# A change to a kernel

A Trainium2 kernel in raw Bass. Each change is traced through the code before it is run; then its result is given, and at the end why.

## The inputs

From the reference program:

~~~python
D_MODEL = 1024
BATCH = 1
SEQ = 1024
DEPTH = 1
DEC_BATCH = 8
DEC_SEQ = 8
PAST_LEN = 1024
PAGE_SIZE = 128
N_HEADS = 8
QK_NOPE = 64
QK_ROPE = 32
V_HEAD = 64
Q_RANK = 384
KV_RANK = 256
MLA_WIDTH = N_HEADS * V_HEAD
QK_SCALE = (QK_NOPE + QK_ROPE) ** -0.5
ROPE_BASE = 10000.0
Q_BLOCK = 128
N_GROUPS = 8
GROUP_DIM = 64
GMLP_WIDTH = N_GROUPS * GROUP_DIM
CHUNK = 128
OFF_KV = Q_RANK
OFF_KR = OFF_KV + KV_RANK
OFF_G = OFF_KR + QK_ROPE
IN_COLS = OFF_G + 2 * GMLP_WIDTH
MIX_WIDTH = MLA_WIDTH + GMLP_WIDTH
D_FF = -(-8 * D_MODEL // (3 * 256)) * 256
EPS = 1e-6
kernel_name = "hymba_mla_gmlp_decoder_step"
_drawn_inputs = setup_inputs
def setup_inputs(seed: int = 0) -> dict:
    key = jax.random.key(seed)
    ks = iter(jax.random.split(key, 32))
    f32 = jnp.float32
    def nrm(shape, scale):
        return jax.random.normal(next(ks), shape, f32) * scale
    def gain(shape):
        return 1.0 + 0.05 * jax.random.normal(next(ks), shape, f32)
    n_pages = PAST_LEN // PAGE_SIZE
    n_used = DEC_BATCH * n_pages
    n_pool = n_used + (n_used + 3) // 4
    page_table = jax.random.permutation(next(ks), n_pool)[:n_used].reshape(DEC_BATCH, n_pages).astype(jnp.int32)
    return {
        "x_prompt": nrm((BATCH, SEQ, D_MODEL), 1.0),
        "x_sample": nrm((DEC_BATCH, DEC_SEQ, D_MODEL), 1.0),
        "cache_ckv": nrm((DEPTH, n_pool, PAGE_SIZE, KV_RANK), 1.0),
        "cache_krope": nrm((DEPTH, n_pool, PAGE_SIZE, QK_ROPE), 1.0),
        "page_table": page_table,
        "norm1_g": gain((DEPTH, D_MODEL)),
        "w_in": nrm((DEPTH, D_MODEL, IN_COLS), D_MODEL ** -0.5),
        "q_norm_g": gain((DEPTH, Q_RANK)),
        "w_q_up": nrm((DEPTH, Q_RANK, N_HEADS * (QK_NOPE + QK_ROPE)), Q_RANK ** -0.5),
        "kv_norm_g": gain((DEPTH, KV_RANK)),
        "w_uk": nrm((DEPTH, KV_RANK, N_HEADS, QK_NOPE), KV_RANK ** -0.5),
        "w_uv": nrm((DEPTH, KV_RANK, N_HEADS, V_HEAD), KV_RANK ** -0.5),
        "v_norm_g": gain((DEPTH, GMLP_WIDTH)),
        "v_norm_b": nrm((DEPTH, GMLP_WIDTH), 0.02),
        "w_spatial": nrm((DEPTH, N_GROUPS, CHUNK, CHUNK), CHUNK ** -0.5),
        "b_spatial": 1.0 + nrm((DEPTH, N_GROUPS, CHUNK), 0.1),
        "out_norm_mla_g": gain((DEPTH, MLA_WIDTH)),
        "out_norm_gmlp_g": gain((DEPTH, GMLP_WIDTH)),
        "w_out": nrm((DEPTH, MIX_WIDTH, D_MODEL), MIX_WIDTH ** -0.5),
        "norm2_g": gain((DEPTH, D_MODEL)),
        "w_gate": nrm((DEPTH, D_MODEL, D_FF), D_MODEL ** -0.5),
        "w_up": nrm((DEPTH, D_MODEL, D_FF), D_MODEL ** -0.5),
        "w_down": nrm((DEPTH, D_FF, D_MODEL), D_FF ** -0.5),
        "final_norm_g": gain((D_MODEL,)),
    }
def setup_inputs(seed=0):
    import zlib
    import numpy as np
    out = dict(_drawn_inputs(seed))
    spreads = {}
    factors = {'v_norm_b': 2.873}
    for name, (base, spread) in spreads.items():
        noise = np.random.default_rng([zlib.crc32(name.encode()), seed]).standard_normal(out[name].shape)
        drawn = base * np.exp(spread * noise) if base else spread * noise
        out[name] = __import__('jax').numpy.asarray(drawn.astype(out[name].dtype))
    for name, factor in factors.items():
        out[name] = (out[name] * factor).astype(out[name].dtype)
    return out
~~~

## The kernel

This version passes the check below. Parts that the changes do not touch are left out, as marked.

~~~python
from contextlib import ExitStack
import concourse.bass as bass
from concourse import mybir
F32 = mybir.dt.float32
F32R = mybir.dt.float32r
I32 = mybir.dt.int32
ALU = mybir.AluOpType
ACT = mybir.ActivationFunctionType
AX = mybir.AxisListType
P = 128
D = 1024
SEQ = 1024
NB, TS = 8, 8
NS = NB * TS
T = SEQ + NS
KD = D // P
H = 8
NOPE, ROPE, VH = 64, 32, 64
QK = NOPE + ROPE
QR, KVR = 384, 256
KQ, KC = QR // P, KVR // P
G, GD = 8, 64
GW = G * GD
KG = GW // P
FF = 2816
NF = FF // P
PAGES, PAGE, POOL = 8, 128, 80
EPS = 1e-6
SCALE = QK ** -0.5
CH = [(0, 384), (384, 384), (768, 320)]
NC = len(CH)
CH1 = [(0, 128), (128, 256), (384, 384), (768, 320)]
J_N1 = 0
J_N2 = J_N1 + len(CH1)
J_N3 = J_N2 + 2 * NC
J_N4 = J_N3 + NC
J_N5 = J_N4 + NC
# ... lines 38 to 45 stand in the diff
N_V, N_SP, N_U, N_IN = 0, 4, 5, 9
N_HEAD = N_IN + KQ + KC + 1
N_OUT = N_HEAD + 2 * PAIRS
N_FF = N_OUT + KD
MIXED = [*range(KG, 2 * KG), *range(KG)]
U_SPLITS, U_LOWS = (3, 4, 5, 6), (4, 5, 6, 7)
SUM_LAG = 3
BODY = 6
# ... lines 54 to 70 left out
def build(nc, d):
    ctx = ExitStack()
    with ctx:
        class Region:
            def __init__(self, start, end=None):
                self.start, self.here, self.end = start, start, end
            def put(self, name, shape, dt=F32):
                n = 4
                for s in shape[1:]:
                    n *= s
                t = nc.alloc_sbuf_tensor_at(name, shape, dt, offset=self.here)
                self.here += (n + 31) // 32 * 32
                assert self.end is None or self.here <= self.end, name
                return t
        small = Region((nc.sbuf_base + 63) // 64 * 64)
        ident = small.put("ident", [P, P])
        ones = small.put("ones", [P, P])
# ... lines 88 to 98 stand in the diff
        bs, bs8 = small.put("bs", [P, G]), small.put("bs8", [NS, G])
        pages = small.put("pages", [1, NB * PAGES], I32)
        mhalf = small.put("mhalf", [P, 1])
        stat6, mv = small.put("stat6", [P, 2, 6]), small.put("mv", [P, 2, 2])
        sums = small.put("sums", [P, 3])
# ... lines 104 to 109 stand in the diff
        W0 = C0 + 4 * T * KD + 1024
        R0 = W0 + 4 * 4096
        assert R0 + 2 * 4096 <= nc.sbuf_usable_end, (R0 + 8192, nc.sbuf_usable_end)
        raw = Region(R0).put("raw", [P, 2, 1024])
        reg = Region(W0, R0)
        wH, wL = [None, None], [None, None]
        for s in range(2):
            wH[s], wL[s] = reg.put(f"w{s}H", [P, 1024], F32R), reg.put(f"w{s}L", [P, 1024], F32R)
        reg = Region(W0, R0)
# ... lines 119 to 122 left out
        reg = Region(A0, B0)
        hH, hL = reg.put("hH", [P, KD, T], F32R), reg.put("hL", [P, KD, T], F32R)
        reg = Region(B0, C0)
# ... lines 126 to 134 left out
        reg = Region(C0, W0)
        uwH, uwL = reg.put("uwH", [P, KD, GW], F32R), reg.put("uwL", [P, KD, GW], F32R)
        reg = Region(B0, C0 - 4 * KG * T)
# ... lines 138 to 141 left out
        PT1 = reg.here
        ckv = reg.put("ckv", [P, KC, T])
        uvH = reg.put("uvH", [P, KC, P], F32R)
        reg = Region(C0, W0)
# ... lines 146 to 149 left out
        reg = Region(A0, B0)
        kH, kL = reg.put("kH", [P, 2, SEQ], F32R), reg.put("kL", [P, 2, SEQ], F32R)
        qH, qL = reg.put("qH", [P, 2, SEQ], F32R), reg.put("qL", [P, 2, SEQ], F32R)
        hvH, hvL = reg.put("hvH", [P, 8, P], F32R), reg.put("hvL", [P, 8, P], F32R)
        prob = reg.put("prob", [P, prob_at(8)])
        KR0 = reg.here
# ... lines 156 to 174 stand in the diff
        sqm = reg.put("sqm", [P, KG, 384])
        ukT = Region(R0).put("ukT", [NOPE, H, KVR])
        reg = Region(A0, B0)
        mH, mL = reg.put("mH", [P, 2 * KG, T], F32R), reg.put("mL", [P, 2 * KG, T], F32R)
        sq2 = Region(B0).put("sq2", [P, 3, T])
        x2 = Region(C0, W0).put("x2", [P, KD, T])
        reg = Region(B0, C0)
        h2H, h2L = reg.put("h2H", [P, KD, T], F32R), reg.put("h2L", [P, KD, T], F32R)
        sq3 = Region(B0).put("sq3", [P, 10, 384])
        reg = Region(A0, B0)
# ... lines 185 to 190 left out
        ps = ctx.enter_context(nc.psum_tensor("ps", [P, 8, 512], F32))
# ... lines 192 to 194 left out
        def sem(name):
            return ctx.enter_context(nc.semaphore(name))
        ld_norm1, ld_const, ld_cs, ld_uk, ld_uv = (
            sem(n) for n in ("ld_norm1", "ld_const", "ld_cs", "ld_uk", "ld_uv"))
        ld_x = [sem(f"ld_x{c}") for c in range(len(CH1))]
        ld_x2 = [sem(f"ld_x2_{j}") for j in range(4)]
# ... lines 201 to 208 stand in the diff
        v_ready, v_gelu, v_b1, v_b2, v_ve, v_rv, v_n1, v_n2, v_fin, v_hi, v_lo = (
            sem("v_" + n) for n in ("ready", "gelu", "b1", "b2", "ve", "rv", "n1", "n2", "fin", "hi", "lo"))
        sp_ready, sp_free = sem("sp_ready"), sem("sp_free")
# ... lines 212 to 222 stand in the diff
        t_ready, t_hi, t_free, pv_x, o_free = (sem(n) for n in ("t_ready", "t_hi", "t_free", "pv_x", "o_free"))
        q4_ready, q4_e = sem("q4_ready"), sem("q4_e")
        s4_ready, s4_mk, s4_mx, s4_nm, s4_exp, s4_rc = (
            sem("s4_" + n) for n in ("ready", "mk", "mx", "nm", "exp", "rc"))
        t4_ready, t4_a, t4_b, t4_new, pv4, o4_tok, o4_ready, o4, a4, a4_e = (
            sem(n) for n in ("t4_ready", "t4_a", "t4_b", "t4_new", "pv4", "o4_tok", "o4_ready", "o4", "a4", "a4_e"))
        n3_x = sem("n3_x")
        m_hi, m_lo, w_ready, w_free = sem("m_hi"), sem("m_lo"), sem("w_ready"), sem("w_free")
        n4_sq, n4_added = sem("n4_sq"), sem("n4_added")
        h2_x, h2_hi, h2_lo = sem("h2_x"), sem("h2_hi"), sem("h2_lo")
        gu_ready, f_silu, f_act, f_hi, f_lo, dn_ready, y_free = (
            sem(n) for n in ("gu_ready", "f_silu", "f_act", "f_hi", "f_lo", "dn_ready", "y_free"))
        n5_sq, n5_add, n5_x = sem("n5_sq"), sem("n5_add"), sem("n5_x")
# ... lines 236 to 238 left out
        CONST = 16 * len(const_loads)
# ... lines 240 to 243 left out
        def _(sp_):
            def piece(n, src, width=1024):
                if n >= 2:
                    sp_.wait_ge(split_lo, n - 1)
                sp_.dma_start(raw[:, n % 2, 0:width], src).then_inc(raw_full[n % 2], 16)
# ... lines 249 to 252 left out
            for t, name in ((ident, "ident"), (g1, "g1")):
                sp_.dma_start(t[:, :], d[name]).then_inc(ld_norm1, 16)
# ... lines 255 to 260 left out
            for t, name in const_loads:
                full = tuple(slice(None) for _ in t.shape)
                sp_.dma_start(t[full], d[name]).then_inc(ld_const, 16)
# ... lines 264 to 267 left out
            sp_.wait_ge(v_fin, NT)
            sp_.dma_start(d["v_out"], vs[0:NS, :]).then_inc(out_v, 16)
            sp_.dma_start(cs[:, :], d["cs"]).then_inc(ld_cs, 16)
            for m in range(KQ + KC + 1):
                piece(N_IN + m, d["w_in"][m])
            for p in range(PAIRS):
                piece(N_HEAD + 2 * p, d["w_qk"][p])
                piece(N_HEAD + 2 * p + 1, d["w_uv"][p], KC * P)
                if p == 0:
                    sp_.wait_ge(n2_x, KQ * NC + KC * NC)
# ... lines 278 to 318 stand in the diff
                    j = m - 2
                    sp_.dma_start(x2[:, 2 * j:2 * j + 2, :], d["x"][:, 2 * j:2 * j + 2, :]).then_inc(ld_x2[j], 16)
                piece(N_OUT + m, d["w_out"][m])
            with sp_.Fori(0, NF // 2) as i:
                for j in range(BODY):
                    n = N_FF + j
                    sp_.wait_ge(split_lo, BODY * i + (n - 1))
                    src = d["w_ff"][bass.ds(BODY * i + j, 1), :, :].rearrange("a p n -> (a p) n")
                    sp_.dma_start(raw[:, n % 2, :], src).then_inc(raw_full[n % 2], 16)
            for c, (c0, n) in enumerate(CH):
                for k in (0, KD // 2):
                    half = slice(k, k + KD // 2)
                    sp_.wait_ge(n5_x, KD * c + k + KD // 2)
                    sp_.dma_start(d["y"][:, half, c0:c0 + n], x2[:, half, c0:c0 + n]).then_inc(out_y, 16)
            sp_.wait_ge(out_v, 16)
            sp_.wait_ge(out_ckv, 16)
            sp_.wait_ge(out_kr, 16)
            sp_.wait_ge(out_y, 2 * 16 * NC)
        @block.gpsimd
        def _(pool):
            def split(n, hi, lo, width=1024, turns=0, i=0):
                r = raw[:, n % 2, 0:width]
                pool.wait_ge(raw_full[n % 2], 16 * (n // 2 + 1) + 8 * turns * i)
                if turns:
                    pool.sem_inc(split_seen, 1)
                pool.tensor_scalar(hi, r, 1.0, 0.0, ALU.mult, ALU.add).then_inc(split_hi, 1)
                if lo is not None:
                    pool.wait_ge(split_hi, n + 1 + turns * i)
                    pool.tensor_tensor(lo, r, hi, ALU.subtract).then_inc(split_lo, 1)
            def power(j):
                pool.wait_ge(nm_mean, j + 1)
                pool.tensor_tensor(rt[:, j % 4, :], ms[:, j % 4, :], mhalf[:, :].broadcast_to((P, 3)),
                                   ALU.pow).then_inc(nm_pow, 1)
# ... lines 352 to 415 left out
            def head_pieces(p):
                if p < 2:
                    pool.wait_ge(z_ready, NC * (KQ + KC + 1 if p else KQ + KC))
                else:
                    pool.wait_ge(gen_ready, GEN * (p - 1))
# ... lines 421 to 424 left out
                split(N_HEAD + 2 * p + 1, uvH[:, :, :].rearrange(flat), uvL[:, :, :].rearrange(flat), KC * P)
            def query_lo(p):
                for hh in range(2):
                    for c, (c0, n) in enumerate(CH):
# ... lines 429 to 436 stand in the diff
                    n = P * (qt + 1)
                    row = prob[:, prob_at(qt):prob_at(qt) + n]
                    pool.wait_ge(s_rc, r + 1)
                    pool.tensor_tensor(row, row, rsm[:, r % 4:r % 4 + 1].broadcast_to((P, n)),
                                       ALU.mult).then_inc(s_pn, 1)
# ... lines 442 to 448 stand in the diff
            head_pieces(1)
            normalise(0)
            for u in range(UNITS):
                p = u // 4
                if u % 4 == 3 and u < UNITS - 1:
# ... lines 454 to 467 stand in the diff
                if m >= 3:
                    add_squares(m - 2)
            add_squares(KD - 2)
            def ff_pieces(first, i, after_h2):
# ... lines 472 to 515 left out
        def _(pe):
            def mm3(out, wh, wl, xh, xl, start, stop):
                nc.tensor.matmul(out, wh, xh, start=start, stop=False)
                nc.tensor.matmul(out, wh, xl, start=False, stop=False)
                return nc.tensor.matmul(out, wl, xh, start=False, stop=stop)
# ... lines 521 to 539 left out
            for t in range(NT):
# ... lines 541 to 548 left out
                cols = slice(P * t, P * t + m)
# ... lines 550 to 562 left out
            def spatial():
                pe.wait_ge(split_lo, N_U)
                pe.wait_ge(v_lo, NT - 1)
                for g in range(G):
# ... lines 567 to 572 left out
                    cols = slice(GD * g, GD * g + GD)
# ... lines 574 to 582 left out
            for t in range(NT + 2):
                if t < NT:
# ... lines 585 to 589 left out
                    cols = slice(P * t, P * t + m)
# ... lines 591 to 661 left out
            def values(p):
# ... lines 663 to 666 left out
                pe.wait_ge(split_lo, N_HEAD + 2 * p + 2)
                for j in range(2):
                    for x in range(4):
                        cols = slice(P * (4 * j + x), P * (4 * j + x) + P)
# ... lines 671 to 674 left out
            def score(u, qi):
                p, hh, blk = u // 4, u // 2 % 2, u % 2
                if u % 4 == 0 and qi < 2:
                    pe.wait_ge(gen_free, GEN * (p + 1) - 2 * (1 - qi))
                pe.wait_ge(q_lo, 2 * NC * p + NC * hh + (4 * blk + qi) // 3 + 1)
                if u == 0 and qi == 0:
                    pe.wait_ge(kr_lo, 2)
                    pe.wait_ge(made_r, 2)
                r, qt = 4 * u + qi, 4 * blk + qi
                if r >= 2:
                    pe.wait_ge(s_exp, r - 1)
                q = slice(P * qt, P * qt + P)
# ... lines 687 to 694 stand in the diff
                blk = u % 2
                nk = 4 * (blk + 1)
                def turn(kt):
                    x = tr_count(u) + kt
# ... lines 699 to 731 left out
            def sample_queries():
                pe.wait_ge(ld_uk, 16)
                pe.wait_ge(q_s, H)
                pe.wait_ge(s_exp, 4 * UNITS)
                for r in range(KC):
                    for h in range(H):
                        last = nc.tensor.matmul(ps[:, r, NS * h:NS * h + NS], ukT[:, h, P * r:P * r + P],
                                                qs[0:NOPE, :, h, :], start=True, stop=True)
# ... lines 740 to 772 stand in the diff
                pe.wait_ge(s4_exp, g + 1)
                if g:
                    pe.wait_ge(t4_a, g)
                    pe.wait_ge(t4_b, g)
                else:
                    pe.wait_ge(o_free, UNITS)
# ... lines 779 to 781 left out
                nc.tensor.transpose(ps[0:NS, 3 * (g % 2) + 2, NS:NS + P], sp[:, g % 2, NEW:NEW + NS],
                                    ident[:, :]).then_inc(t4_ready, 1)
            def sample_product(g):
                pe.wait_ge(t4_a, g + 1)
                pe.wait_ge(t4_b, g + 1)
                pe.wait_ge(t4_new, g + 1)
                bank = 3 * (g % 2) + 2
# ... lines 789 to 796 left out
            def sample_latents(g):
                pe.wait_ge(o4_tok, g + 1)
                if g == 3:
                    pe.wait_ge(o4, KC)
                for r in range(KC):
                    last = nc.tensor.transpose(ps[:, g % 3, P * r:P * r + P], otok[:, g, P * r:P * r + P],
                                               ident[:, :])
                last.then_inc(o4_ready, 1)
# ... lines 805 to 820 left out
            sample_product(0)
            sum_squares(J_N3 + 1, 1, sqm, KG, CH[1][1])
            sample_turn(1)
            spread(J_N3, 0, CH[0][1])
# ... lines 825 to 834 stand in the diff
            sample_product(3)
            sample_latents(3)
            pe.wait_ge(o4, KC * DUOS)
            pe.wait_ge(ld_uv, 16)
# ... lines 839 to 853 left out
            for m in range(KD):
                s = m % 2
                pe.wait_ge(split_lo, N_OUT + m + 1)
# ... lines 857 to 932 left out
        def _(act):
            def hi(out, x, scale=1.0):
                return nc.scalar.activation(out, x, ACT.Copy, scale=scale)
# ... lines 936 to 990 left out
            def move(q):
# ... lines 992 to 995 left out
                hi(out, ps[:, q % 4, 0:n]).then_inc(z_free, 1)
# ... lines 997 to 1003 left out
            def hi2(j):
# ... lines 1005 to 1007 left out
                hi(out[:, :, c0:c0 + n], x[:, :, c0:c0 + n]).then_inc(n2_hi, 1)
# ... lines 1009 to 1014 left out
            for q in range(9, 12):
                move(q)
            for q in range(12, 15):
                move(q)
# ... lines 1019 to 1027 stand in the diff
                    act.wait_ge(s_ready, 16 * p)
                if i >= 2:
                    j = 2 * NC * p + i - 2
                    n = CH[(i - 2) % NC][1]
                    if j >= 3:
                        act.wait_ge(q_lo, j - 2)
                        act.wait_ge(q_s, (j - 2) // NC)
                    hi(qt_[0:NOPE, j % 3, 0:n], ps[0:NOPE, i % 4, 0:n]).then_inc(q_nope, 1)
                else:
                    c0 = 512 * i
                    for hh in range(2):
                        hi(kH[0:NOPE, hh, c0:c0 + 512],
                           ps[NOPE * hh:NOPE * hh + NOPE, i % 4, :]).then_inc(gen_hi, 1)
                if i >= 3:
                    query_hi(p, i - 1)
# ... lines 1043 to 1054 stand in the diff
                    hi(hvH[:, 4 * j:4 * j + 4, :].rearrange("p x n -> p (x n)"), ps[:, 4 + j, :]).then_inc(vg_hi, 1)
            def exponential(u, qi):
                r, qt = 4 * u + qi, 4 * (u % 2) + qi
                n, s = P * (qt + 1), r % 4
                act.wait_ge(s_nm, r + 1)
# ... lines 1060 to 1065 left out
            def move_weighed(u):
                p, hh, blk = u // 4, u // 2 % 2, u % 2
                act.wait_ge(pv_x, tr_count(u + 1))
                part = slice(VH * hh, VH * hh + VH)
                hi(aT[part, p, 512 * blk:512 * blk + 512], ps[part, 6 + u % 2, :]).then_inc(o_free, 1)
            def move_turned(u):
                blk = u % 2
                for kt in range(4 * (blk + 1)):
# ... lines 1074 to 1078 left out
                    hi(pTH[:, x % 4, c0:512], ps[:, 4 + x % 2, c0:512]).then_inc(t_hi, 1)
# ... lines 1080 to 1091 left out
            for qi in range(4):
                exponential(0, qi)
            def move_queries():
                act.wait_ge(q4_ready, 1)
                for r in range(KC):
# ... lines 1097 to 1102 stand in the diff
                if u == UNITS - 1:
                    move_queries()
                move_turned(u)
                if u % 4 == 3 and u < UNITS - 1:
                    move_values(p + 1)
            move_weighed(UNITS - 1)
            def sample_exp(g):
                s = g % 2
                act.wait_ge(s4_nm, g + 1)
                if g >= 2:
                    act.wait_ge(t4_ready, g - 1)
                    act.wait_ge(s4_rc, g - 1)
                nc.scalar.activation(sp[:, s, :], psf[:, 1536 * s:1536 * s + NEW + NS], ACT.Exp,
                                     bias=nmx[:, s:s + 1], scale=SCALE,
                                     accum_out=sm[:, s:s + 1]).then_inc(s4_exp, 1)
            def move_sample_turned(g):
                act.wait_ge(t4_ready, g + 1)
                if g:
                    act.wait_ge(pv4, g)
                hi(spT[:, 0:4, :].rearrange("p j n -> p (j n)"), ps[:, 6, :]).then_inc(t4_a, 1)
            def move_sample_product(g):
                act.wait_ge(pv4, g + 1)
                act.wait_ge(s4_rc, g + 1)
                hi(otok[:, g, :], ps[:, 3 * (g % 2) + 2, KVR:2 * KVR],
                   rsm[:, g % 2:g % 2 + 1]).then_inc(o4_tok, 1)
            def squares3(c):
                c0, n = CH[c]
                if c:
                    act.wait_ge(nm_sum, J_N3 + c)
                squares(J_N3 + c, sqm[:, :, 0:n], aT[:, :, c0:c0 + n])
            act.wait_ge(o_free, UNITS)
            squares3(0)
            sample_exp(0)
            move_sample_turned(0)
            sample_exp(1)
            squares3(1)
# ... lines 1139 to 1148 stand in the diff
            squares3(NC - 1)
            for c, (c0, n) in enumerate(CH):
                for k in MIXED:
                    x, gain = (aT, g_mla) if k < KG else (gT, g_gmlp)
                    if c == NC - 1 and k == 0:
                        act.wait_ge(n3_x, NC)
                    hi(mH[:, k, c0:c0 + n], x[:, k % KG, c0:c0 + n],
                       gain[:, k % KG:k % KG + 1]).then_inc(m_hi, 1)
# ... lines 1157 to 1165 left out
            def hi4(c):
                c0, n = CH[c]
                for k in range(KD):
                    j = KD * c + k
                    act.wait_ge(h2_x, j + 1)
                    hi(h2H[:, k, c0:c0 + n], htmp[:, j % 4, 0:n]).then_inc(h2_hi, 1)
# ... lines 1172 to 1199 left out
        def _(dve):
# ... lines 1201 to 1317 left out
            def low2(j):
                c0, n = CH[j % NC]
                x, h, lo = (cq, cqH, cqL) if j < NC else (ckv, ckH, ckL)
# ... lines 1321 to 1327 left out
            def rope_key(c):
                c0, n = CH[c]
                b = (NC * (KQ + KC) + c) % 4
                cols = slice(c0, c0 + n)
                nc.vector.tensor_tensor(kr[NOPE:QK, cols], ps[NOPE:QK, b, 0:n], cs[NOPE:QK, cols],
                                        ALU.mult).then_inc(kr_a, 1)
                if c:
                    dve.wait_ge(kr_ok, c)
                nc.vector.tensor_tensor(qr2[NOPE:QK, 0:n], ps[QK:P, b, 0:n], cs[QK:P, cols],
                                        ALU.mult).then_inc(kr_a, 1)
                dve.wait_ge(kr_a, 2 * c + 2)
                nc.vector.tensor_tensor(kr[NOPE:QK, cols], kr[NOPE:QK, cols], qr2[NOPE:QK, 0:n],
                                        ALU.add).then_inc(kr_ok, 1)
            for j in range(NC, 2 * NC):
                norm2(j)
            dve.wait_ge(ld_cs, 16)
            dve.wait_ge(z_ready, NC * (KQ + KC + 1))
            rope_key(0)
            rope_key(1)
# ... lines 1347 to 1353 stand in the diff
                if i >= 2:
# ... lines 1355 to 1376 stand in the diff
                        dve.wait_ge(gen_hi, 4 * p + 2 * i + hh + 1)
                        ins = nc.vector.tensor_tensor(kL[0:NOPE, hh, c0:c0 + 512],
                                                      ps[NOPE * hh:NOPE * hh + NOPE, i % 4, :],
                                                      kH[0:NOPE, hh, c0:c0 + 512], ALU.subtract)
                    ins.then_inc(gen_free, 1)
            def move_values(p):
                flat = "p x n -> p (x n)"
                for j in range(2):
                    dve.wait_ge(vg_hi, 2 * p + j + 1)
                    nc.vector.tensor_tensor(hvL[:, 4 * j:4 * j + 4, :].rearrange(flat), ps[:, 4 + j, :],
                                            hvH[:, 4 * j:4 * j + 4, :].rearrange(flat),
                                            ALU.subtract).then_inc(vg_free, 1)
            def invert(r):
# ... lines 1390 to 1397 left out
                if qi == 3:
                    qt = 4 * (u % 2) + 3
# ... lines 1400 to 1402 left out
            def maximum(u, qi):
                r, qt = 4 * u + qi, 4 * (u % 2) + qi
# ... lines 1405 to 1442 left out
            def sample_max(g):
                s = g % 2
                new = psf[:, 1536 * s + NEW:1536 * s + NEW + NS]
                dve.wait_ge(s4_ready, g + 1)
                nc.vector.tensor_tensor(new, new, smask[:, g, :], ALU.add).then_inc(s4_mk, 1)
                dve.wait_ge(s4_mk, g + 1)
                nc.vector.tensor_reduce(mx[:, s:s + 1], psf[:, 1536 * s:1536 * s + NEW + NS], AX.X,
                                        ALU.max).then_inc(s4_mx, 1)
                dve.wait_ge(s4_mx, g + 1)
                nc.vector.tensor_scalar(nmx[:, s:s + 1], mx[:, s:s + 1], -SCALE, None,
                                        ALU.mult).then_inc(s4_nm, 1)
            def sample_sum(g):
                s = g % 2
                dve.wait_ge(s4_exp, g + 1)
                if g >= 2:
                    dve.wait_ge(o4_tok, g - 1)
                nc.vector.reciprocal(rsm[:, s:s + 1], sm[:, s:s + 1]).then_inc(s4_rc, 1)
            def move_sample_turned(g):
                dve.wait_ge(t4_ready, g + 1)
                if g:
                    dve.wait_ge(pv4, g)
                nc.vector.tensor_copy(spT[:, 4:8, :].rearrange("p j n -> p (j n)"), ps[:, 7, :]).then_inc(t4_b, 1)
                nc.vector.tensor_copy(spT[0:NS, PAGES, :],
                                      ps[0:NS, 3 * (g % 2) + 2, NS:NS + P]).then_inc(t4_new, 1)
            def move_latents(g):
                dve.wait_ge(o4_ready, g + 1)
                for r in range(KC):
                    out = olat[:, r, :].rearrange("p (h b t) -> p b h t", h=H, b=NB)[:, 2 * g:2 * g + 2, :, :]
                    nc.vector.tensor_copy(out, ps[:, g % 3, P * r:P * r + P].rearrange(
                        "p (b h t) -> p b h t", b=2, h=H)).then_inc(o4, 1)
            dve.wait_ge(s_pn, 3 * UNITS)
            dve.wait_ge(s_pd, UNITS)
            def scale_heads(c, bank):
                c0, n = CH[c]
                dve.wait_ge(nm_spread, J_N3 + c + 1)
                x = aT[:, :, c0:c0 + n]
                nc.vector.tensor_tensor(x, x, ps[:, bank, 0:n].unsqueeze(1).broadcast_to((P, KG, n)),
                                        ALU.mult).then_inc(n3_x, 1)
# ... lines 1481 to 1483 left out
            sample_max(1)
            factors(J_N3, 0, GW, CH[0][1])
            sample_sum(1)
            move_sample_turned(1)
# ... lines 1488 to 1502 stand in the diff
                    x, gain = (aT, g_mla) if k < KG else (gT, g_gmlp)
                    if c == 0 and k == 0:
                        factors(J_N3 + NC - 1, 6, GW, CH[NC - 1][1])
                    if c == NC - 1 and k == 0:
                        scale_heads(NC - 1, 6)
                    dve.wait_ge(m_hi, 2 * KG * c + j + 1)
                    nc.vector.scalar_tensor_tensor(mL[:, k, c0:c0 + n], x[:, k % KG, c0:c0 + n],
                                                   gain[:, k % KG:k % KG + 1], mH[:, k, c0:c0 + n],
                                                   ALU.mult, ALU.subtract).then_inc(m_lo, 1)
            def columns4(c):
                columns(J_N4 + c, 4 + c, D, CH[c][1], picked)
            for m in range(KD):
                dve.wait_ge(ld_x2[m // 2], 16)
                for c, (c0, n) in enumerate(CH):
# ... lines 1517 to 1519 left out
                    nc.vector.tensor_tensor(x, x, ps[:, q % 4, 0:n], ALU.add).then_inc(w_free, 1)
# ... lines 1521 to 1593 left out
def kernel(**inputs):
# ... lines 1595 to 1600 left out
    arr = {"x": x.T.reshape(KD, P, T).transpose(1, 0, 2)}
# ... lines 1602 to 1617 left out
    arr["bs8"] = np.tile(a["b_spatial"][0][:, :TS].T, (NB, 1))
# ... lines 1619 to 1626 left out
    arr["w_uvr"] = a["w_uv"][0].reshape(KC, P, GW).transpose(1, 0, 2)
    pool = a["cache_ckv"].shape[1]
    rec = np.zeros((pool, P, REC), f)
    ckv = a["cache_ckv"][0]
# ... lines 1631 to 1637 stand in the diff
    down = a["w_down"][0].reshape(NF, P, D)
    arr["w_ff"] = np.stack([gate[0::2], up[0::2], gate[1::2], up[1::2], down[0::2], down[1::2]],
                           1).reshape(3 * NF, P, 1024)
    for name, key, k in (("g1", "norm1_g", KD), ("gq", "q_norm_g", KQ), ("gkv", "kv_norm_g", KC),
                         ("g_mla", "out_norm_mla_g", KG), ("g_gmlp", "out_norm_gmlp_g", KG),
                         ("g2", "norm2_g", KD)):
        arr[name] = _by_tile(a[key][0], k)
# ... lines 1645 to 1648 left out
    cs = np.zeros((P, T), f)
    cs[NOPE:QK] = np.tile(np.cos(ang), (2, 1))
# ... lines 1651 to 1676 left out
~~~

## The check

Each version is built for the chip and then run in the instruction-level simulator with its race detector on. The run must end, and the outputs must be finite and agree with the reference within bounds. A version can fail by a data race, a semaphore race, a deadlock, NaN or inf, wrong values, a read of memory that it has not written, or a refusal by the build. The simulator fills memory that was never written with NaN and refuses most reads of bytes that still belong to an earlier tile.

## Change 1, to the kernel above

~~~diff
--- before.py
+++ after.py
@@ -38,8 +38,9 @@
 NT = 9
 PAIRS = H // 2
 UNITS = 4 * PAIRS
-REC = 2 * KVR
-CB = 4
+REC = 2 * KVR + ROPE
+BLOCKS = P // ROPE
+CB = 6
 DUOS = NB // 2
 NEW = PAGES * PAGE
 GEN = 2 * NC + 2
@@ -88,11 +89,7 @@
         cmask, cmaskR = small.put("cmask", [P, P]), small.put("cmaskR", [P, P], F32R)
         identR = small.put("identR", [P, P], F32R)
         smask = small.put("smask", [P, DUOS, NS])
-        qr2 = small.put("qr2", [P, 384])
         diag = small.put("diag", [P, 3, P])
-        rope0 = small.here
-        cs = small.put("cs", [P, T])
-        vgb = Region(rope0).put("vgb", [P, 2, GW])
         g1, gq, gkv = small.put("g1", [P, KD]), small.put("gq", [P, KQ]), small.put("gkv", [P, KC])
         g_mla, g_gmlp = small.put("g_mla", [P, KG]), small.put("g_gmlp", [P, KG])
         g2, gf = small.put("g2", [P, KD]), small.put("gf", [P, KD])
@@ -104,6 +101,10 @@
         ms, rt = small.put("ms", [P, 4, 3]), small.put("rt", [P, 4, 3])
         ve, rv, ssq = (small.put(n, [P, 4]) for n in ("ve", "rv", "ssq"))
         mx, nmx, sm, rsm = (small.put(n, [P, 4]) for n in ("mx", "nmx", "sm", "rsm"))
+        qr2 = small.put("qr2", [P, 384])
+        rope0 = small.here = (small.here + 63) // 64 * 64
+        cs = small.put("cs", [P, T])
+        vgb = Region(rope0).put("vgb", [P, 2, GW])
         A0 = (small.here + 63) // 64 * 64
         B0 = A0 + 8 * T * KD + 1024
         C0 = B0 + 8 * T * KD
@@ -156,19 +157,20 @@
         kr = reg.put("kr", [P, T])
         qt_ = reg.put("qt", [P, 3, 384])
         qs = reg.put("qs", [P, NB, H, TS])
-        reg = Region(A0, KR0)
+        reg = Region(rope0, KR0)
         cp2, cp3 = reg.put("cp2", [P, PAGES, REC]), reg.put("cp3", [P, PAGES, REC])
-        assert reg.here == A0 + 4 * 8 * SEQ
+        assert reg.here <= A0 + 4 * 8 * SEQ
+        cp4 = reg.put("cp4", [P, PAGES, REC])
         sp = reg.put("sprob", [P, 2, NEW + NS])
-        cpr2, cpr3 = reg.put("cpr2", [P, PAGES, PAGE]), reg.put("cpr3", [P, PAGES, PAGE])
         otok = Region(KR0 + 4 * T, B0).put("otok", [P, DUOS, KVR])
-        cpr0, cpr1 = (Region(PT1 + 4 * T * r).put(f"cpr{r}", [P, PAGES, PAGE]) for r in range(KC))
-        cpr = [cpr0, cpr1, cpr2, cpr3]
-        cp1 = Region(C0 + 4 * KG * T, W0).put("cp1", [P, PAGES, REC])
+        qz = [Region(PT1 + 4 * T * r, PT1 + 4 * T * r + 4 * SEQ).put(f"qz{r}", [P, 2, NB, NS]) for r in range(2)]
+        cp1 = Region(C0 + 4 * KG * T, W0 - 1024).put("cp1", [P, PAGES, REC])
+        cp5 = Region(W0 - 1024, R0).put("cp5", [P, PAGES, REC])
         reg = Region(B0, PT0)
-        olat = reg.put("olat", [P, KC, 512])
-        cp = [reg.put("cp0", [P, PAGES, REC]), cp1, cp2, cp3]
+        cp0 = reg.put("cp0", [P, PAGES, REC])
+        cp = [cp0, cp1, cp2, cp3, cp4, cp5]
         qlat, ctok = reg.put("qlat", [P, KC, 512]), reg.put("ctok", [NS, KVR])
+        olat = Region(rope0, A0).put("olat", [P, KC, 512])
         reg = Region(PT0, PT1)
         uvr = reg.put("uvr", [P, KC, GW])
         spT = reg.put("spT", [P, PAGES + 1, P])
@@ -201,8 +203,8 @@
         raw_full = [sem(f"raw_full{s}") for s in range(2)]
         cp_full = [sem(f"cp_full{s}") for s in range(CB)]
         out_v, out_ckv, out_kr, out_y = sem("out_v"), sem("out_ckv"), sem("out_kr"), sem("out_y")
-        made, made_r, sp_masked, split_seen, split_hi, split_lo = (
-            sem(n) for n in ("made", "made_r", "sp_masked", "split_seen", "split_hi", "split_lo"))
+        made, made_r, made_z, sp_masked, split_seen, split_hi, split_lo = (
+            sem(n) for n in ("made", "made_r", "made_z", "sp_masked", "split_seen", "split_hi", "split_lo"))
         nm_sq, nm_sum, nm_pick, nm_column, nm_mean, nm_pow, nm_diag, nm_spread = (
             sem("nm_" + n) for n in ("sq", "sum", "pick", "column", "mean", "pow", "diag", "spread"))
         n1_x, n1_hi, n1_lo = (sem("n1_" + n) for n in ("x", "hi", "lo"))
@@ -212,11 +214,10 @@
         u_ready, u_gelu, u_g, u_sq, u_ve, u_rv, u_gn, u_tr, u_out = (
             sem("u_" + n) for n in ("ready", "gelu", "g", "sq", "ve", "rv", "gn", "tr", "out"))
         z_ready, z_free = sem("z_ready"), sem("z_free")
-        kr_a, kr_ok, kr_hi, kr_lo = sem("kr_a"), sem("kr_ok"), sem("kr_hi"), sem("kr_lo")
+        kr_a, kr_ok, kr_two, kr_hi, kr_lo = (sem("kr_" + n) for n in ("a", "ok", "two", "hi", "lo"))
         n2_x, n2_hi, n2_lo = (sem("n2_" + n) for n in ("x", "hi", "lo"))
         gen_ready, gen_free, gen_hi = sem("gen_ready"), sem("gen_free"), sem("gen_hi")
-        q_nope, q_cos, q_rope, q_hi, q_lo, q_s = (
-            sem("q_" + n) for n in ("nope", "cos", "rope", "hi", "lo", "s"))
+        q_nope, q_hi, q_lo, q_s = (sem("q_" + n) for n in ("nope", "hi", "lo", "s"))
         vg_ready, vg_hi, vg_free = sem("vg_ready"), sem("vg_hi"), sem("vg_free")
         s_ready, s_mx, s_nm, s_exp, s_rc, s_pn, s_pd = (
             sem("s_" + n) for n in ("ready", "mx", "nm", "exp", "rc", "pn", "pd"))
@@ -278,41 +279,37 @@
                     sp_.dma_start(d["ckv_out"], ckv[:, :, :]).then_inc(out_ckv, 16)
                     sp_.wait_ge(kr_ok, NC)
                     sp_.dma_start(d["kr_out"], kr[NOPE:QK, :]).then_inc(out_kr, 16)
-            for m in range(2):
-                piece(N_OUT + m, d["w_out"][m])
             def page_numbers(b):
                 return [sp_.value_load(pages[0:1, b * PAGES + j:b * PAGES + j + 1], min_val=0,
                                        max_val=POOL - 1) for j in range(PAGES)]
-            def fetch(b, numbers, latents=True, ropes=True):
+            def fetch(b, numbers):
                 for j, page in enumerate(numbers):
-                    if latents:
-                        src = d["cache"][bass.ds(page, 1), :, :].rearrange("a p n -> (a p) n")
-                        sp_.dma_start(cp[b % CB][:, j, :], src).then_inc(cp_full[b % CB], 16)
-                    if ropes:
-                        src = d["cache_r"][bass.ds(page, 1), :, :].rearrange("a p n -> (a p) n")
-                        sp_.dma_start(cpr[b % CB][NOPE:QK, j, :], src).then_inc(cp_full[b % CB], 16)
+                    src = d["cache"][bass.ds(page, 1), :, :].rearrange("a p n -> (a p) n")
+                    sp_.dma_start(cp[b % CB][:, j, :], src).then_inc(cp_full[b % CB], 16)
+            sp_.wait_ge(ld_const, CONST)
+            early = range(6)
+            numbers = {b: page_numbers(b) for b in early}
+            sp_.wait_ge(split_lo, N_OUT)
+            sp_.dma_start(ukT[:, :, :], d["w_ukT"]).then_inc(ld_uk, 16)
             sp_.wait_ge(gen_ready, GEN * PAIRS)
-            sp_.wait_ge(ld_const, CONST)
-            fetch(0, page_numbers(0), ropes=False)
-            sp_.wait_ge(split_lo, N_OUT + 2)
-            sp_.dma_start(ukT[:, :, :], d["w_ukT"]).then_inc(ld_uk, 16)
+            fetch(0, numbers[0])
             sp_.wait_ge(vg_ready, 2 * PAIRS)
-            fetch(1, page_numbers(1), ropes=False)
-            sp_.wait_ge(out_ckv, 16)
-            sp_.wait_ge(n2_lo, 2 * NC)
-            for b in range(2):
-                fetch(b, page_numbers(b), latents=False)
+            for b in (1, 5):
+                fetch(b, numbers[b])
             sp_.wait_ge(s_ready, 4 * UNITS)
-            for b in range(2, CB):
-                fetch(b, page_numbers(b), ropes=False)
+            for b in (2, 3):
+                fetch(b, numbers[b])
             sp_.wait_ge(pv_x, tr_count(UNITS))
-            for b in range(2, CB):
-                fetch(b, page_numbers(b), latents=False)
+            fetch(4, numbers[4])
             sp_.dma_start(uvr[:, :, :], d["w_uvr"]).then_inc(ld_uv, 16)
-            for b in range(CB, NB):
-                numbers = page_numbers(b)
-                sp_.wait_ge(pv4, (b - CB) // 2 + 1)
-                fetch(b, numbers)
+            late = {b: page_numbers(b) for b in range(NB) if b not in early}
+            numbers.update(late)
+            sp_.wait_ge(pv4, 1)
+            for b in (6, 7):
+                fetch(b, numbers[b])
+            sp_.wait_ge(q4_ready, 1)
+            for m in range(2):
+                piece(N_OUT + m, d["w_out"][m])
             sp_.wait_ge(m_lo, 2 * KG * NC)
             for m in range(2, KD):
                 if m < 6:
@@ -429,8 +426,8 @@
                         j = 2 * NC * p + NC * hh + c
                         n = min(n, SEQ - c0)
                         pool.wait_ge(q_hi, j + 1)
-                        pool.tensor_tensor(qL[0:QK, hh, c0:c0 + n], qt_[0:QK, j % 3, 0:n],
-                                           qH[0:QK, hh, c0:c0 + n], ALU.subtract).then_inc(q_lo, 1)
+                        pool.tensor_tensor(qL[:, hh, c0:c0 + n], qt_[:, j % 3, 0:n],
+                                           qH[:, hh, c0:c0 + n], ALU.subtract).then_inc(q_lo, 1)
             def normalise(u):
                 for qi in range(3):
                     r, qt = 4 * u + qi, 4 * (u % 2) + qi
@@ -442,7 +439,7 @@
             head_pieces(0)
             pool.wait_ge(split_lo, N_HEAD + 2)
             pool.wait_ge(kr_hi, 2)
-            pool.tensor_tensor(kL[NOPE:QK, 1, :], kr[NOPE:QK, 0:SEQ], kH[NOPE:QK, 1, :],
+            pool.tensor_tensor(kL[NOPE:P, 1, :], kr[NOPE:P, 0:SEQ], kH[NOPE:P, 1, :],
                                ALU.subtract).then_inc(kr_lo, 1)
             pool.wait_ge(kr_lo, 2)
             query_lo(0)
@@ -454,14 +451,19 @@
                     query_lo(p + 1)
                 if u < UNITS - 1:
                     normalise(u + 1)
+                if u == 0:
+                    pool.wait_ge(out_ckv, 16)
+                    pool.wait_ge(n2_lo, 2 * NC)
+                    for z in qz:
+                        pool.memset(z[:, :, :, :], 0.0).then_inc(made_z, 1)
                 if u % 4 == 3 and p + 2 < PAIRS:
                     head_pieces(p + 2)
-                if UNITS - 4 <= u < UNITS - 2:
-                    pool.wait_ge(gen_ready, GEN * PAIRS)
-                    m = u - (UNITS - 4)
-                    split(N_OUT + m, wH[m % 2][:, :], wL[m % 2][:, :])
-            for j in range(NC):
-                power(J_N3 + j)
+            power(J_N3)
+            power(J_N3 + 1)
+            pool.wait_ge(pv4, DUOS - 1)
+            for m in range(2):
+                split(N_OUT + m, wH[m % 2][:, :], wL[m % 2][:, :])
+            power(J_N3 + 2)
             for m in range(2, KD):
                 pool.wait_ge(w_ready, NC * (m - 1))
                 split(N_OUT + m, wH[m % 2][:, :], wL[m % 2][:, :])
@@ -687,8 +689,8 @@
                 for c0 in range(0, P * (qt + 1), 512):
                     n = min(512, P * (qt + 1) - c0)
                     out = ps[:, 2 * (r % 2) + c0 // 512, :]
-                    last = mm3(out[:, 0:n], qH[0:QK, hh, q], qL[0:QK, hh, q], kH[0:QK, hh, c0:c0 + n],
-                               kL[0:QK, hh, c0:c0 + n], True, c0 + n <= P * qt)
+                    last = mm3(out[:, 0:n], qH[:, hh, q], qL[:, hh, q], kH[:, hh, c0:c0 + n],
+                               kL[:, hh, c0:c0 + n], True, c0 + n <= P * qt)
                 last = nc.tensor.matmul(out[:, n - P:n], identR[:, :], cmaskR[:, :], start=False, stop=True)
                 last.then_inc(s_ready, 1)
             def weigh(u):
@@ -740,33 +742,45 @@
                 last.then_inc(q4_ready, 1)
                 for r in range(KC):
                     last = nc.tensor.transpose(ps[0:NS, 2, P * r:P * r + P], ckv[:, r, SEQ:T], ident[:, :])
+                for k in (NOPE, QK):
+                    for j in range(BLOCKS):
+                        last = nc.tensor.matmul(ps[ROPE * j:ROPE * j + ROPE, 3, :], ident[NOPE:P, k:k + ROPE],
+                                                qs[NOPE:P, :, :, :].rearrange("p b h t -> p (b h t)"),
+                                                start=k == NOPE, stop=k == QK)
                 last.then_inc(q4_ready, 1)
             def sample_scores(g):
                 for b in (2 * g, 2 * g + 1):
-                    pe.wait_ge(cp_full[b % CB], 2 * 16 * PAGES * (b // CB + 1))
+                    pe.wait_ge(cp_full[b % CB], 16 * PAGES * (b // CB + 1))
                 if g == 0:
-                    pe.wait_ge(q4_e, 3)
+                    pe.wait_ge(q4_e, 3 + BLOCKS)
                 elif g == 1:
                     pe.wait_ge(t_free, tr_count(UNITS))
                 else:
                     pe.wait_ge(s4_exp, g - 1)
-                    pe.wait_ge(t4_new, g - 1)
+                    pe.wait_ge(o4_tok, g - 1)
                     pe.wait_ge(n3_x, 2)
                 bank = 3 * (g % 2)
-                for r in range(3):
+                for r in range(KC):
                     for part in range(2):
-                        pg = slice(4 * part, 4 * part + 4)
                         for i in range(2):
                             b = 2 * g + i
-                            q = slice(NS * b, NS * b + NS)
-                            w = qlat[:, r, q] if r < 2 else qs[NOPE:QK, b, :, :].rearrange("p h t -> p (h t)")
-                            x = cp[b % CB][:, pg, P * r:P * r + P] if r < 2 else cpr[b % CB][NOPE:QK, pg, :]
+                            nc.tensor.matmul(ps[NS * i:NS * i + NS, bank + part, :].rearrange("p (g n) -> p g n", g=4),
+                                             qlat[:, r, NS * b:NS * b + NS],
+                                             cp[b % CB][:, 4 * part:4 * part + 4, P * r:P * r + P],
+                                             start=r == 0, stop=False)
+                for part in range(2):
+                    for j in range(BLOCKS):
+                        n = slice(ROPE * j, ROPE * j + ROPE)
+                        for i in range(2):
+                            b = 2 * g + i
                             out = ps[NS * i:NS * i + NS, bank + part, :].rearrange("p (g n) -> p g n", g=4)
-                            nc.tensor.matmul(out, w, x, start=r == 0, stop=r == 2)
+                            nc.tensor.matmul(out[:, :, n], qz[j // 2][:, j % 2, b, :],
+                                             cp[b % CB][:, 4 * part:4 * part + 4, 2 * KVR:REC],
+                                             start=False, stop=j == BLOCKS - 1)
                 for r in range(3):
                     w = (qlat[:, r, 2 * NS * g:2 * NS * g + 2 * NS] if r < 2 else
-                         qs[NOPE:QK, 2 * g:2 * g + 2, :, :].rearrange("p b h t -> p (b h t)"))
-                    x = ckv[:, r, SEQ:T] if r < 2 else kr[NOPE:QK, SEQ:T]
+                         qs[NOPE:P, 2 * g:2 * g + 2, :, :].rearrange("p b h t -> p (b h t)"))
+                    x = ckv[:, r, SEQ:T] if r < 2 else kr[NOPE:P, SEQ:T]
                     last = nc.tensor.matmul(ps[:, bank + 2, 0:NS], w, x, start=r == 0, stop=r == 2)
                 last.then_inc(s4_ready, 1)
             def sample_turn(g):
@@ -825,10 +839,10 @@
             sample_product(1)
             spread(J_N3 + 1, 1, CH[1][1])
             sample_scores(2)
+            sample_scores(3)
             sample_turn(2)
+            sample_latents(0)
             sample_product(2)
-            sample_scores(3)
-            sample_latents(0)
             sample_latents(1)
             sample_turn(3)
             sample_latents(2)
@@ -1019,9 +1033,12 @@
                 squares2(q - 12 + NC)
             for j in range(2 * NC):
                 hi2(j)
-            act.wait_ge(kr_ok, NC)
+            for c, (c0, n) in enumerate(CH):
+                act.wait_ge(kr_ok, c + 1)
+                hi(kr[QK:P, c0:c0 + n], kr[NOPE:QK, c0:c0 + n]).then_inc(kr_two, 1)
+            act.wait_ge(kr_two, NC)
             for hh in range(2):
-                hi(kH[NOPE:QK, hh, :], kr[NOPE:QK, 0:SEQ]).then_inc(kr_hi, 1)
+                hi(kH[NOPE:P, hh, :], kr[NOPE:P, 0:SEQ]).then_inc(kr_hi, 1)
             def move_gen(p, i):
                 act.wait_ge(gen_ready, GEN * p + i + 1)
                 if i == 0 and p:
@@ -1043,12 +1060,12 @@
             def query_hi(p, i):
                 j = 2 * NC * p + i - 2
                 hh, (c0, n) = (i - 2) // NC, CH[(i - 2) % NC]
-                act.wait_ge(q_rope, j + 1)
+                act.wait_ge(gen_free, GEN * p + i + 1)
                 n = min(n, SEQ - c0)
-                hi(qH[0:QK, hh, c0:c0 + n], qt_[0:QK, j % 3, 0:n]).then_inc(q_hi, 1)
+                hi(qH[:, hh, c0:c0 + n], qt_[:, j % 3, 0:n]).then_inc(q_hi, 1)
                 if c0 + n == SEQ:
-                    hi(qs[0:QK, :, 2 * p + hh, :],
-                       qt_[0:QK, j % 3, n:n + NS].rearrange("p (b t) -> p b t", b=NB)).then_inc(q_s, 1)
+                    hi(qs[:, :, 2 * p + hh, :],
+                       qt_[:, j % 3, n:n + NS].rearrange("p (b t) -> p b t", b=NB)).then_inc(q_s, 1)
             def move_values(p):
                 for j in range(2):
                     act.wait_ge(vg_ready, 2 * p + j + 1)
@@ -1097,6 +1114,10 @@
                     hi(qlat[:, r, :].rearrange("p (b h t) -> p b h t", b=NB, h=H),
                        ps[:, r, :].rearrange("p (h b t) -> p b h t", b=NB, h=H)).then_inc(q4_e, 1)
                 act.wait_ge(q4_ready, 2)
+                act.wait_ge(made_z, 2)
+                for j in range(BLOCKS):
+                    k = slice(ROPE * j, ROPE * j + ROPE)
+                    hi(qz[j // 2][k, j % 2, :, :].rearrange("p b n -> p (b n)"), ps[k, 3, :]).then_inc(q4_e, 1)
                 hi(ctok[:, :], ps[0:NS, 2, 0:KVR]).then_inc(q4_e, 1)
             for u in range(UNITS):
                 p = u // 4
@@ -1139,10 +1160,12 @@
             move_sample_product(0)
             move_sample_turned(1)
             move_sample_product(1)
-            for g in range(2, DUOS):
-                sample_exp(g)
-                move_sample_turned(g)
-                move_sample_product(g)
+            sample_exp(2)
+            move_sample_turned(2)
+            sample_exp(3)
+            move_sample_product(2)
+            move_sample_turned(3)
+            move_sample_product(3)
             act.wait_ge(a4, 1)
             hi(aT[:, :, SEQ:T], ps[:, 2, 0:KG * NS].rearrange("p (k n) -> p k n", k=KG)).then_inc(a4_e, 1)
             act.wait_ge(a4_e, 1)
@@ -1347,7 +1370,7 @@
             low2(2 * NC - 1)
             rope_key(2)
             dve.wait_ge(kr_hi, 1)
-            nc.vector.tensor_tensor(kL[NOPE:QK, 0, :], kr[NOPE:QK, 0:SEQ], kH[NOPE:QK, 0, :],
+            nc.vector.tensor_tensor(kL[NOPE:P, 0, :], kr[NOPE:P, 0:SEQ], kH[NOPE:P, 0, :],
                                     ALU.subtract).then_inc(kr_lo, 1)
             def move_gen(p, i):
                 dve.wait_ge(gen_ready, GEN * p + i + 1)
@@ -1355,22 +1378,12 @@
                     j = 2 * NC * p + i - 2
                     c0, n = CH[(i - 2) % NC]
                     cols = slice(c0, c0 + n)
-                    x = qt_[NOPE:QK, j % 3, 0:n]
                     if j >= 3:
                         dve.wait_ge(q_lo, j - 2)
                         dve.wait_ge(q_s, (j - 2) // NC)
-                    nc.vector.tensor_tensor(x, ps[NOPE:QK, i % 4, 0:n], cs[NOPE:QK, cols],
-                                            ALU.mult).then_inc(q_cos, 1)
                     dve.wait_ge(q_nope, j + 1)
-                    if j:
-                        dve.wait_ge(q_rope, j)
-                    else:
-                        dve.wait_ge(kr_ok, NC)
-                    nc.vector.tensor_tensor(qr2[NOPE:QK, 0:n], ps[QK:P, i % 4, 0:n], cs[QK:P, cols],
+                    nc.vector.tensor_tensor(qt_[NOPE:P, j % 3, 0:n], ps[NOPE:P, i % 4, 0:n], cs[NOPE:P, cols],
                                             ALU.mult).then_inc(gen_free, 1)
-                    dve.wait_ge(gen_free, GEN * p + i + 1)
-                    dve.wait_ge(q_cos, j + 1)
-                    nc.vector.tensor_tensor(x, x, qr2[NOPE:QK, 0:n], ALU.add).then_inc(q_rope, 1)
                 else:
                     c0 = 512 * i
                     for hh in range(2):
@@ -1488,15 +1501,16 @@
             scale_heads(0, 0)
             factors(J_N3 + 1, 1, GW, CH[1][1])
             scale_heads(1, 1)
-            for g in range(2, DUOS):
-                sample_max(g)
-                sample_sum(g)
-                if g == DUOS - 1:
-                    move_latents(0)
-                    move_latents(1)
-                move_sample_turned(g)
-            for g in range(2, DUOS):
-                move_latents(g)
+            sample_max(2)
+            sample_sum(2)
+            sample_max(3)
+            move_sample_turned(2)
+            move_latents(0)
+            sample_sum(3)
+            move_latents(1)
+            move_sample_turned(3)
+            move_latents(2)
+            move_latents(3)
             dve.wait_ge(a4, 1)
             for c, (c0, n) in enumerate(CH):
                 for j, k in enumerate(MIXED):
@@ -1631,7 +1645,8 @@
     rec[:, :, 0:KVR] = ckv.transpose(0, 2, 1).reshape(pool, KC, P, PAGE).transpose(0, 2, 1, 3).reshape(pool, P, KVR)
     rec[:, :, KVR:2 * KVR] = ckv
     arr["cache"] = rec
-    arr["cache_r"] = a["cache_krope"][0].transpose(0, 2, 1)
+    rec[:, :, 2 * KVR:REC] = a["cache_krope"][0].reshape(pool, BLOCKS, ROPE, ROPE).transpose(0, 1, 3, 2).reshape(
+        pool, P, ROPE)
     arr["pages"] = a["page_table"].reshape(1, NB * PAGES)
     arr["w_out"] = _pieces(a["w_out"][0], 2 * KG)
     gate, up = _pieces(a["w_gate"][0], KD), _pieces(a["w_up"][0], KD)
~~~

### Trace

1. Hunks in order.
- REC becomes 512+32 = 544, BLOCKS = 4 and CB = 6.
- `qr2`, `cs` and `vgb` move to the end of `small`.
- `cp2`, `cp3`, `cp4` and `sprob` are placed from `rope0`. `qz` replaces `cpr` over `ckv`. `cp0` and `olat` move, `cp1` grows with REC, and `cp5` is new.
- Semaphores `made_z` and `kr_two` are new. `q_cos` and `q_rope` go.
- SP: page numbers load early, fetch order is new, and the first two `w_out` pieces come later.
- Pool: `qL` and `kL` cover 128 rows, `qz` gets a memset, and the `w_out` splits wait on `pv4`.
- PE: K = 128 scores, folding matmuls into bank 3, four rope blocks per part, and `sample_scores(3)` earlier.
- ACT: `kr` is doubled, `qz` filled, tail reordered. DVE: one rope multiply, tail reordered. Host: the rope part is packed into `rec`.

2. Space. `small` entries are multiples of 32, and 4*T = 4352 = 68*64. Rounding before or after `cs` gives the same A0, so growth is zero. One record buffer is 8*544*4 = 17408 bytes. `cp2` and `cp3` end at A0-4352+34816 = A0+30464, which is ≤ A0+32768. `cp4` ends at A0+47872 and `sprob` (8704) at A0+56576. KR0 = A0+32768+8192+18432 = A0+59392. They fit.

3. `cp1` runs C0+17408..C0+34816, and W0-1024 = C0+34816: exact. `cp5` runs W0-1024..W0+16384 = R0: exact. The B0 region needs 17408+4096+1024 = 22528, where 25600 fitted before. Each `qz` is 2*8*64*4 = 4096 = 4*SEQ and ends where the 64 sample columns of `ckv` begin. `olat` takes 4096 of 4352.

4. Are old bytes dead at each fetch? `cp2`/`cp3` cover `cs`, `kH`, `kL`, `qH` and part of `qL`. SP waits `s_ready` 64. PE reached that through `q_lo`, which follows `q_hi`, which follows `gen_free`, the multiply that reads `cs`. `cp4` covers the end of `qL`, `hvH`, `hvL` and part of `prob`. `pv_x` at `tr_count(UNITS)` follows the last turns and weighing products. Both close.

5. `cp5` covers the weight slots. SP has waited `split_lo` N_OUT, `gen_ready` GEN*PAIRS and `vg_ready` 8. The slots are next written by `split(N_OUT + m, ...)` after `pool.wait_ge(pv4, DUOS - 1)`. Sequence 5 belongs to g = 2, whose product gives the third `pv4`. What lines 119 to 149 place in the 1024 bytes below W0 is not printed; the late `vg_ready` wait follows all generation and value products.

6. `cp0` and `cp1` are reused for b = 6 and 7 after `pv4` 1, which is product(0). PE then waits 16*8*2 = 256 on each slot, and each DMA batch adds 128. Closed.

7. `olat` shares bytes with `cp2`. The first writer, `move_latents(0)`, waits `o4_ready` 1. Its PE transpose is issued after product(1), the last reader of b = 2. The Trainium skill's TensorE page states that matmuls complete in program order. No overlap.

8. Raw slots: `ukT` is 8192 bytes, all of `raw`. SP waits `split_lo` N_OUT before loading it, and `q4_ready` 1 before `piece(N_OUT)`. That increment follows the r loop over `ukT`. Closed by that wait.

9. SP keeps 48 page values live from `early = range(6)`, against 8 per call before. The old program made 12 calls, 96 loads; the new one makes 64. The register limit is not given, so no refusal can be shown.

10. `qz`: the memset waits `out_ckv` 16 and `n2_lo` 6. The DMA and both split readers are done; PE reads only `ckv[:, r, SEQ:T]`. ACT waits `made_z` 2 before filling partitions 32j. Other rows stay zero, so K = 128 reads no unwritten byte.

11. Rope query: `qt_[NOPE:P]` holds cosine rows 64..95 and rotated rows 96..127. Is their missing addition made elsewhere? ACT copies `kr` into rows 96..127, so the product adds both parts. `kr_two` 3 precedes `kH[NOPE:P]`, and both `kL` subtractions precede PE's `kr_lo` 2. For cached pages, `ident[NOPE:P, k:k+ROPE]` with k = 64 and 96 adds the halves into bank 3.

12. The fold starts four groups in one bank, each in its own 32-partition quadrant. The skill's PSUM page says `first_mm` clears bits per bank and quadrant, so k = 96 still accumulates. Bank 3 was a score bank; `s_exp` 64 is awaited first. `sample_scores(0)` waits `q4_e` 3+4 = 7 = 2+4+1.

13. Block math: host partition 32j+r, column t holds key[32j+t][r]. `out[:, :, n]` selects columns 32j..32j+31 of each page, and `qz` block j is non-zero at partitions 32j..32j+31. Values match. `stop` is set only for j = 3; the same PSUM page says `last_mm` has no observable effect on hardware, and the written bits are already set at r = 0.

14. Generation hazards. DVE reads bank i%4 after `q_nope` j+1, so ACT has left it. ACT's `query_hi` waits `gen_free` GEN*p+i+1, which DVE increments for that i. For p = 0, i = 2 that is 3, counting i = 0 and 1. Slot reuse at j = 5 waits `q_lo` 3 and `q_s` 1. The removed `kr_ok` and `q_rope` waits served `qr2`, no longer used here.

15. Tail banks. Scores(3) uses banks 3 to 5 after `s4_exp` 2 and `o4_tok` 2. The dropped `t4_new` wait is implied, since product(1) waits `t4_new` 2. Scores(2) has banks 0 to 2; latents(0) writes bank 0 after turn(2), which waits `s4_exp` 3. Latents(1) takes bank 1 later; latents(2) takes bank 2 after `o4_tok` 3; latents(3) takes bank 0 after `o4` 2.

16. Tail deadlock? PE runs scores 2, scores 3, turn 2, latents 0, product 2, latents 1, turn 3. DVE's max(3) needs `s4_ready` 4, already issued, then gives `t4_b` 3. ACT turns 2 and runs exp(3) with `s4_nm` 4, `t4_ready` 2 and `s4_rc` 2. DVE's sum(3) needs `s4_exp` 4. Product(2) gives `pv4` 3, releasing both third moves and Pool's splits. `n3_x` 2 needs only the two powers placed before that wait. Every step has a provider.

17. Weighing: no certain fault appears. Residual risks are the 48 live page values and unprinted layout lines. The riskiest new access is `cp5` over the weight slots and the bytes below W0; `sp_.wait_ge(vg_ready, 2 * PAIRS)` and Pool's `pv4` wait close it. The forecast is a pass.

Verdict before the run: it passes the check (chance of passing: 80 in 100).

### Result

The version passed the check. It also gave the right result on a Trainium2 chip.

## Why change 1 passed

A near version failed with a data race:

~~~text
PsumBankConflict: PSUM bank conflict (core 0): PE WRITE(ps) and the earlier PE WRITE(ps) both use PSUM bank 3, partitions 0-31, and nothing orders them: the earlier instruction is PE instruction #2359 and engine PE is only synchronized with PE instructions through #2331. PSUM collision: two Tensor Engine matmuls from different row tiles (stationary operands at SBUF partitions 64 and 96, tiling mode 32x32) write the same PSUM bank quadrant (partitions 0-31 and 0-31) without ordering. The PE array runs different row tiles of one tiling mode concurrently; on trn2 this is NRT error 1004 (PSUM_COLLISION) at 4 or more fp32 columns per matmul and silently wrong sums at 1-2 columns.
[cut]
~~~

From that version to this one (the hunks that bear on the fault; 2 others are left out):

~~~diff
--- before.py
+++ after.py
@@ -164,5 +164,5 @@
         sp = reg.put("sprob", [P, 2, NEW + NS])
         otok = Region(KR0 + 4 * T, B0).put("otok", [P, DUOS, KVR])
-        qr4 = Region(PT1, PT1 + 4 * SEQ).put("qr4", [P, NB, NS])
+        qz = [Region(PT1 + 4 * T * r, PT1 + 4 * T * r + 4 * SEQ).put(f"qz{r}", [P, 2, NB, NS]) for r in range(2)]
         cp1 = Region(C0 + 4 * KG * T, W0 - 1024).put("cp1", [P, PAGES, REC])
         cp5 = Region(W0 - 1024, R0).put("cp5", [P, PAGES, REC])
@@ -204,6 +204,6 @@
         cp_full = [sem(f"cp_full{s}") for s in range(CB)]
         out_v, out_ckv, out_kr, out_y = sem("out_v"), sem("out_ckv"), sem("out_kr"), sem("out_y")
-        made, made_r, sp_masked, split_seen, split_hi, split_lo = (
-            sem(n) for n in ("made", "made_r", "sp_masked", "split_seen", "split_hi", "split_lo"))
+        made, made_r, made_z, sp_masked, split_seen, split_hi, split_lo = (
+            sem(n) for n in ("made", "made_r", "made_z", "sp_masked", "split_seen", "split_hi", "split_lo"))
         nm_sq, nm_sum, nm_pick, nm_column, nm_mean, nm_pow, nm_diag, nm_spread = (
             sem("nm_" + n) for n in ("sq", "sum", "pick", "column", "mean", "pow", "diag", "spread"))
@@ -452,4 +452,9 @@
                 if u < UNITS - 1:
                     normalise(u + 1)
+                if u == 0:
+                    pool.wait_ge(out_ckv, 16)
+                    pool.wait_ge(n2_lo, 2 * NC)
+                    for z in qz:
+                        pool.memset(z[:, :, :, :], 0.0).then_inc(made_z, 1)
                 if u % 4 == 3 and p + 2 < PAIRS:
                     head_pieces(p + 2)
@@ -739,8 +744,7 @@
                     last = nc.tensor.transpose(ps[0:NS, 2, P * r:P * r + P], ckv[:, r, SEQ:T], ident[:, :])
                 for k in (NOPE, QK):
-                    r = slice(k, k + ROPE)
                     for j in range(BLOCKS):
-                        last = nc.tensor.matmul(ps[ROPE * j:ROPE * j + ROPE, 3, :], ident[r, r],
-                                                qs[r, :, :, :].rearrange("p b h t -> p (b h t)"),
+                        last = nc.tensor.matmul(ps[ROPE * j:ROPE * j + ROPE, 3, :], ident[NOPE:P, k:k + ROPE],
+                                                qs[NOPE:P, :, :, :].rearrange("p b h t -> p (b h t)"),
                                                 start=k == NOPE, stop=k == QK)
                 last.then_inc(q4_ready, 1)
@@ -749,5 +753,5 @@
                     pe.wait_ge(cp_full[b % CB], 16 * PAGES * (b // CB + 1))
                 if g == 0:
-                    pe.wait_ge(q4_e, 4)
+                    pe.wait_ge(q4_e, 3 + BLOCKS)
                 elif g == 1:
                     pe.wait_ge(t_free, tr_count(UNITS))
@@ -767,10 +771,10 @@
                 for part in range(2):
                     for j in range(BLOCKS):
-                        k, n = slice(ROPE * j, ROPE * j + ROPE), slice(ROPE * j, ROPE * j + ROPE)
+                        n = slice(ROPE * j, ROPE * j + ROPE)
                         for i in range(2):
                             b = 2 * g + i
                             out = ps[NS * i:NS * i + NS, bank + part, :].rearrange("p (g n) -> p g n", g=4)
-                            nc.tensor.matmul(out[:, :, n], qr4[k, b, :],
-                                             cp[b % CB][k, 4 * part:4 * part + 4, 2 * KVR:REC],
+                            nc.tensor.matmul(out[:, :, n], qz[j // 2][:, j % 2, b, :],
+                                             cp[b % CB][:, 4 * part:4 * part + 4, 2 * KVR:REC],
                                              start=False, stop=j == BLOCKS - 1)
                 for r in range(3):
@@ -1111,6 +1115,8 @@
                        ps[:, r, :].rearrange("p (h b t) -> p b h t", b=NB, h=H)).then_inc(q4_e, 1)
                 act.wait_ge(q4_ready, 2)
-                act.wait_ge(out_ckv, 16)
-                hi(qr4[:, :, :].rearrange("p b n -> p (b n)"), ps[:, 3, :]).then_inc(q4_e, 1)
+                act.wait_ge(made_z, 2)
+                for j in range(BLOCKS):
+                    k = slice(ROPE * j, ROPE * j + ROPE)
+                    hi(qz[j // 2][k, j % 2, :, :].rearrange("p b n -> p (b n)"), ps[k, 3, :]).then_inc(q4_e, 1)
                 hi(ctok[:, :], ps[0:NS, 2, 0:KVR]).then_inc(q4_e, 1)
             for u in range(UNITS):
~~~

The riskiest place is the new folding of the rope query in bank 3. Two matmuls there add into the same 32-partition quadrant. In the near version they used `ident[r, r]` and `qs[r, ...]` with `r` starting at 64 and then at 96. With K = 32 and M = 32, those are two row tiles of one 32x32 mode. The message reports exactly those starts, bank 3 and partitions 0-31. It does not name the source line, but the cached rope blocks have 64 stationary columns (`NS`), so the 32x32 mode and partitions 0-31 fit the fold's j = 0 pair.

The passing version writes `ident[NOPE:P, k:k + ROPE]` and `qs[NOPE:P, ...]`. Both k passes now contract the same 64 rows starting at 64, so only one row tile is used. The `k` column slice selects which half is added.

The cached rope blocks had the same shape of fault: `qr4[k, b, :]` at starts 0, 32, 64 and 96 went into one score bank. They now contract all 128 rows of `qz`. The unused rows are zero because of `pool.memset(z[:, :, :, :], 0.0)` and `act.wait_ge(made_z, 2)`. The printed message does not report these blocks, and their repair was not run on its own, so this part is inferred.

The rule comes from the message and the Trainium skill's PSUM page: row tiles of one tiling mode may not write one bank quadrant unordered. Completion in program order does not lift it.

The trace in hindsight. The trace never raised row tiles, though, so it reached the pass without closing the real risk. Step 12 dealt with quadrants, written bits and the `q4_e` count of 7, and step 10 noted "K = 128", but neither asked which stationary start partitions share a bank. Step 17 named `cp5` as riskiest, while the near run failed in bank 3. The build and the run settle the 48 live page values of step 9 and found no race over the bytes below W0 in step 5, which rested on left-out lines.

To carry over. When a change adds matmuls with K below 128 that accumulate into one PSUM bank quadrant, list each stationary operand's start partition and tile size. Different row tiles of one mode may not write one bank quadrant unordered; one cure, used here, is one shared row range with zeros in the unused rows.
